# A change to a kernel

A Trainium2 kernel in Tile. Each change is traced through the code before it is run; then its result is given, and at the end why.

## The inputs

From the reference program:

~~~python
D_MODEL = 1024
BATCH = 1
SEQ = 128
DEPTH = 1
DEC_BATCH = 1
DEC_SEQ = 2048
PAST_LEN = 128
GRID_W = 64
MIX_WIDTH = D_MODEL
A_WIDTH = MIX_WIDTH // 2
B_WIDTH = MIX_WIDTH - A_WIDTH
HEAD_DIM = 64
A_HEADS = A_WIDTH // HEAD_DIM
DECAY_LORA = 64
ICLR_LORA = 64
IN_WIDTH = 4 * A_WIDTH + 4 * B_WIDTH
IN_SPLITS = tuple(int(s) for s in np.cumsum([A_WIDTH] * 4 + [B_WIDTH] * 3))
NORM_EPS = 1e-6
GN_EPS = 64e-5
kernel_name = "bidir_rwkv7_shortconv_hybrid_dit_step"
_drawn_inputs = setup_inputs
def setup_inputs(seed: int = 0) -> dict:
    key = jax.random.key(seed)
    ks = jax.random.split(key, 32)
    f32 = jnp.float32
    L = DEPTH
    def nrm(k, shape, s):
        return jax.random.normal(k, shape, f32) * s
    return {
        "x_prompt": nrm(ks[0], (BATCH, SEQ, D_MODEL), 1.0),
        "x_sample": nrm(ks[1], (DEC_BATCH, DEC_SEQ, D_MODEL), 1.0),
        "c": nrm(ks[2], (DEC_BATCH, D_MODEL), 1.0),
        "state_wkv": nrm(ks[3], (DEC_BATCH, DEPTH, 2, A_HEADS, HEAD_DIM, HEAD_DIM), 0.5),
        "c_ctx": nrm(ks[4], (D_MODEL,), 1.0),
        "w_ada": nrm(ks[5], (L, D_MODEL, 3 * D_MODEL), 0.5 * D_MODEL ** -0.5),
        "b_ada": nrm(ks[6], (L, 3 * D_MODEL), 0.02),
        "norm_g": 1.0 + nrm(ks[7], (L, D_MODEL), 0.02),
        "w_in": nrm(ks[8], (L, D_MODEL, IN_WIDTH), D_MODEL ** -0.5),
        "shift_mu": jax.random.uniform(ks[9], (L, 3, A_WIDTH), f32),
        "decay_w0": jax.random.uniform(ks[10], (L, 2, A_WIDTH), f32, -4.0, 1.0),
        "decay_down": nrm(ks[11], (L, 2, D_MODEL, DECAY_LORA), D_MODEL ** -0.5),
        "decay_up": nrm(ks[12], (L, 2, DECAY_LORA, A_WIDTH), 0.5 * DECAY_LORA ** -0.5),
        "iclr_bias": nrm(ks[13], (L, 2, A_WIDTH), 0.5),
        "iclr_down": nrm(ks[14], (L, 2, D_MODEL, ICLR_LORA), D_MODEL ** -0.5),
        "iclr_up": nrm(ks[15], (L, 2, ICLR_LORA, A_WIDTH), 0.5 * ICLR_LORA ** -0.5),
        "kk_scale": 0.85 + nrm(ks[16], (L, A_WIDTH), 0.05),
        "ka_scale": 1.0 + nrm(ks[17], (L, A_WIDTH), 0.05),
        "bonus_rk": nrm(ks[18], (L, A_WIDTH), 0.1),
        "gn_w": 1.0 + nrm(ks[19], (L, A_WIDTH), 0.02),
        "gn_b": nrm(ks[20], (L, A_WIDTH), 0.02),
        "conv_w": nrm(ks[21], (L, 3, B_WIDTH), 3.0 ** -0.5),
        "w_out": nrm(ks[22], (L, MIX_WIDTH, D_MODEL), MIX_WIDTH ** -0.5),
        "final_g": 1.0 + nrm(ks[23], (D_MODEL,), 0.02),
    }
def setup_inputs(seed=0):
    import zlib
    import numpy as np
    out = dict(_drawn_inputs(seed))
    spreads = {}
    factors = {'state_wkv': 8.0, 'gn_w': 8.0, 'gn_b': 8.0, 'final_g': 2.904}
    for name, (base, spread) in spreads.items():
        noise = np.random.default_rng([zlib.crc32(name.encode()), seed]).standard_normal(out[name].shape)
        drawn = base * np.exp(spread * noise) if base else spread * noise
        out[name] = __import__('jax').numpy.asarray(drawn.astype(out[name].dtype))
    for name, factor in factors.items():
        out[name] = (out[name] * factor).astype(out[name].dtype)
    return out
~~~

## The kernel

This version passes the check below. Parts that the changes do not touch are left out, as marked.

~~~python
import numpy as np
from contextlib import ExitStack
import concourse.bass as bass
from concourse import mybir
from concourse.masks import make_identity
F32 = mybir.dt.float32
F32R = mybir.dt.float32r
BF16 = mybir.dt.bfloat16
AF = mybir.ActivationFunctionType
ALU = mybir.AluOpType
PSUM = bass.MemoryType.PSUM
DRAM = bass.MemoryType.DRAM
NT = 2176
NCTX = 128
BLK = [(0, 384), (384, 384), (768, 384), (1152, 384), (1536, 384), (1920, 256)]
THIRD = [(0, 1), (2, 3), (4, 5)]
DEC = 0.6065306597126334
V_MU, V_W0, V_IB, V_KK, V_KA, V_RK, V_GW, V_GB, V_CW, V_NG, V_BSH, V_BSC, V_C, V_CC = (
    0, 12, 20, 28, 32, 36, 40, 44, 48, 60, 68, 76, 84, 92)
NV = 100
D_MU1, D_MUH, D_W0H, D_IBH, D_KA2, D_RKQ, D_GWH, D_GBH, D_CWH = 0, 12, 24, 32, 40, 44, 48, 52, 56
ND = 68
class Ctx:
    pass
def place(d, h):
    x = 1 - h if d == 0 else h
    return slice(x * 64, x * 64 + 64)
class Pool:
    def __init__(self, K, name, side, bufs=1, space=None):
        kw = dict(space=space) if space else {}
        self.cm = K.tc.tile_pool(name=name, bufs=bufs, side=side, reuse_waits="tile", **kw)
        self.tile = self.cm.__enter__().tile
    def close(self):
        self.cm.__exit__(None, None, None)
def phase1(K):
    nc, tc, A, S = K.nc, K.tc, K.A, K.S
    V, G, P, T = nc.vector, nc.gpsimd, nc.scalar, nc.tensor
    cp = Pool(K, "p1c", "left")
    wp = Pool(K, "p1w", "left", 2)
    hl = Pool(K, "p1h", "left", 2)
    tp = Pool(K, "p1t", "left")
    ca = Pool(K, "p1ca", "right")
    hr = Pool(K, "p1hr", "right")
    ta_ = Pool(K, "p1ta", "right")
    pmm = Pool(K, "pmm", "left", 5, PSUM)
    pax = Pool(K, "pax", "right", 3, PSUM)
    idt = cp.tile([128, 128], F32, name="idt")
    make_identity(nc, idt)
    vec = cp.tile([128, NV], F32, name="vec")
    nc.sync.dma_start(vec[:], A["vec"])
    ones = tp.tile([128, 128], F32, tag="pv", name="ones", bufs=1)
    nc.sync.dma_start(ones[:], A["cst"][:, 0:128])
    onr = cp.tile([128, 128], F32R, name="onr")
    V.tensor_copy(onr[:], ones[:])
    onf = cp.tile([128, 128], F32R, name="onf")
    V.tensor_scalar(onf[:], ones[:], 0.0, 1.0, ALU.mult, ALU.add)
    smask = ca.tile([128, 384], BF16, name="smask")
    eps = cp.tile([128, 1], F32, name="eps")
    V.memset(eps[:], 1e-6)
    nln2 = cp.tile([128, 1], F32, name="nln2")
    V.memset(nln2[:], -0.6931471805599453)
    dv = cp.tile([128, ND], F32, name="dv")
    def ts(o, i, s1, s2=None, o0=ALU.mult, o1=ALU.add, eng=V):
        if s2 is None:
            eng.tensor_scalar(o, i, s1, None, o0)
        else:
            eng.tensor_scalar(o, i, s1, s2, o0, o1)
# ... lines 68 to 75 left out
    def vcol(i):
        return vec[:, i:i + 1]
    def dcol(i):
        return dv[:, i:i + 1]
    def load_up():
        raw = ta_.tile([128, 2, 2, 512], F32, tag="x", name="upraw", bufs=1)
        for h in range(2):
            nc.sync.dma_start(raw[h * 64:h * 64 + 64], A["wup"].rearrange("n (d p) c -> p n d c", d=2))
        parts = ca.tile([128, 8, 512], F32R, tag="upx", name="ups")
        hi, lo = [parts[:, i:i + 4].rearrange("p (n d) c -> p n d c", d=2) for i in (0, 4)]
        for n in range(2):
            V.tensor_copy(hi[:, n], raw[:, n])
            V.tensor_tensor(lo[:, n], raw[:, n], hi[:, n].bitcast(F32), ALU.subtract)
            for d in range(2):
                up[n, d] = (hi[:, n, d], lo[:, n, d])
    kept = set()
    late = []
    def load_w(cb):
        w = wp.tile([128, 2, 8, 128], F32R, tag="w", name=f"w{cb}_{K.u()}", bufs=4)
        if cb in kept:
            nc.sync.dma_start(w[:].bitcast(F32), S["wsp"][cb])
            return w
        raw = wp.tile([128, 8, 128], F32, tag="wr", name=f"wr{cb}_{K.u()}", bufs=2)
        nc.sync.dma_start(raw[:], A["win"][cb])
        P.copy(w[:, 0], raw[:])
        V.tensor_tensor(w[:, 1], raw[:], w[:, 0].bitcast(F32), ALU.subtract)
        nc.sync.dma_start(S["wsp"][cb], w[:].bitcast(F32))
        kept.add(cb)
        return w
    def run(gen):
        for _ in gen:
            pass
    def make_h(j, x):
        t0, n = BLK[j]
        xt, rt = x
        hh = (hr if j in (0, 3) else hl).tile([128, 2, 8, 384], F32R, tag="h", name=f"h{j}")
        hs[j] = hh
        segs = [(0, 128, 1), (128, n, 0)] if j == 0 else [(0, n, 0)]
        for k in range(8):
# ... lines 115 to 117 left out
            for a, b, s in segs:
                c = slice(a, b)
                V.scalar_tensor_tensor(xt[:, k, c], xt[:, k, c], gs[:, k % 4, s:s + 1], rt[:, c], ALU.mult, ALU.mult)
                P.activation(hh[:, 0, k, c], xt[:, k, c], AF.Identity, bias=sh[:, k % 4, s:s + 1])
                V.scalar_tensor_tensor(hh[:, 1, k, c], xt[:, k, c], sh[:, k % 4, s:s + 1], hh[:, 0, k, c].bitcast(F32), ALU.add, ALU.subtract)
        yield 8
    def dense(w, hh, n, nm):
        ps = pmm.tile([128, 384], F32, tag="mm", name=f"mm{nm}_{K.u()}")
        products(ps, w, hh, n, range(8))
        return ps
    def products(ps, w, hh, n, ks):
        for k in ks:
            T.matmul(ps[:, :n], w[:, 0, k], hh[:, 0, k, :n], start=k == 0, stop=False)
            T.matmul(ps[:, :n], w[:, 0, k], hh[:, 1, k, :n], start=False, stop=False)
            K.dense = T.matmul(ps[:, :n], w[:, 1, k], hh[:, 0, k, :n], start=False, stop=k == 7).ins
    sc = cp.tile([128, 8, 2], F32, name="silu_c")
    th = tp.tile([128, 8, 2], F32, tag="silth", name="silth")
# ... lines 135 to 139 left out
    def load_x(j, pool=ta_, tag="x"):
        t0, n = BLK[j]
        xt = pool.tile([128, 8, 384], F32, tag=tag, name=f"x{j}")
        nc.sync.dma_start(xt[:, :, :n], A["xt"].rearrange("(k p) t -> p k t", p=128)[:, :, t0:t0 + n])
        return xt
    scp = cp.tile([128, 8, 32], F32, name="scp")
    G.memset(scp[:], 0.0)
    V.tensor_copy(scp[:, :, 0:2], sc[:])
    sel = cp.tile([128, 2], F32, name="sel")
    nc.sync.dma_start(sel[:], A["cst"][:, 512:514])
    def mod_rows(ps, wt, ks):
        for i, k in enumerate(ks):
            q = 32 * (k % 4)
            T.matmul(ps[q:q + 32, :], scp[:, k, :], wt[:, i, :], start=k < 4, stop=k >= 4)
    def parts_of(t_, n, nm, eng):
        hi = ta_.tile([128, 384], F32R, tag="hsh", name=f"hsh{nm}", bufs=1)
        lo = ta_.tile([128, 384], F32R, tag="vt", name=f"hsl{nm}", bufs=1)
        P.copy(hi[:, :n], t_[:, :n])
        eng.tensor_tensor(lo[:, :n], t_[:, :n], hi[:, :n].bitcast(F32), ALU.subtract)
        return hi, lo
    def part_sum(o, t_, n, nm, eng=G):
        hi, lo = parts_of(t_, n, nm, eng)
        ps = pax.tile([128, 384], F32, tag="ax", name=f"ps{nm}")
        T.matmul(ps[:, :n], o[:], hi[:, :n], start=True, stop=False)
        T.matmul(ps[:, :n], o[:], lo[:, :n], start=False, stop=True)
        return ps
    def norm(*a):
        run(norm_steps(*a))
        return xb[a[0]]
    def norm_steps(j, xt, eng=G):
        t0, n = BLK[j]
        acc = ta_.tile([128, 384], F32, tag="kk" if j == 1 else "nrm", name=f"ssq{j}", bufs=1)
        P.activation(acc[:, :n], xt[:, 0, :n], AF.Square)
        for k in range(1, 8):
            sq = ta_.tile([128, 384], F32, tag="t", name=f"sqx{j}_{k}", bufs=2)
# ... lines 175 to 178 left out
        ps = part_sum(onf, acc, n, f"q{j}", eng)
# ... lines 180 to 184 left out
    hsl = [hr.tile([128, 8, 512], F32, tag="h", name="wadas0")]
    hsl += [hl.tile([128, 12, 512], F32, tag="h", name=f"wadas{i}") for i in range(1, 3)]
# ... lines 187 to 190 left out
    def first_products(ws, ks):
        n = BLK[0][1]
        if ks[0] == 0:
            psf.extend(pmm.tile([128, 384], F32, tag="mm", name=f"mmf{i}_{K.u()}") for i in range(len(ws)))
        for ps, w in zip(psf[-len(ws):], ws):
            products(ps, w, hs[0], n, ks)
    psm = {}
    for i, b in enumerate((0, 2, 1, 3)):
        pr = pmm.tile([128, 512], F32, tag="mm", name=f"psrow{b}")
        for k2 in range(2):
            wt = hsl[i][:, k2 * 4:k2 * 4 + 4] if i < 3 else hsl[k2 + 1][:, 8:12]
            nc.sync.dma_start(wt, A["wada"][b][:, k2 * 4:k2 * 4 + 4])
            mod_rows(pr, wt, range(k2 * 4, k2 * 4 + 4))
        if i == 0:
# ... lines 205 to 210 left out
        rows = tp.tile([128, 512], F32, tag="pv", name=f"modrow{b}", bufs=1)
        V.tensor_copy(rows[:], pr[:])
        hf = b % 2
        if hf not in psm:
            psm[hf] = pax.tile([128, 8, 2], F32, tag="ax", name=f"psmod{hf}")
        for cb in range(4):
            T.matmul(psm[hf][:, b // 2 * 4 + cb, :], rows[:, cb * 128:(cb + 1) * 128], sel[:], start=True, stop=True)
        if b >= 2:
            gs = cp.tile([128, 4, 2], F32, name=f"gs{hf}")
            sh = cp.tile([128, 4, 2], F32, name=f"sh{hf}")
# ... lines 221 to 236 left out
    NRAW = 2
    rawl = [cp.tile([128, 6, 66], F32, name=f"rawl{i}") for i in range(NRAW)]
    rawc = [cp.tile([128, 130], F32, name=f"rawc{i}") for i in range(1)]
# ... lines 240 to 245 left out
    NPP = 1
    pp = [[ca.tile([128, 6, 65], F32, name=f"pp{d}_{i}") for i in range(NPP)] for d in range(2)]
# ... lines 248 to 250 left out
    carry = cp.tile([128, 2, 3, 64], F32, name="vcarry")
    cnt = dict(raw=0, rawc=0, pp=0)
    def rot(lst, key):
        i = cnt[key]
        cnt[key] = i + 1
        return lst[i % len(lst)]
    def lat_off(j):
        return 128 if j == 0 else 0
    def shifted(ps, j, mi, g, nm, bufs=2):
        t0, n = BLK[j]
        lo = lat_off(j)
        R = (n - lo) // 64
        rp = rot(rawl, "raw")
        P.copy(rp[:, :R, 1:65], ps[:, lo:n].rearrange("p (r c) -> p r c", c=64))
        q1 = tp.tile([128, 384], F32, tag="q1", name=f"q1{nm}_{K.u()}", bufs=2)
        P.activation(q1[:, :n], ps[:, :n], AF.Identity, scale=dcol(D_MU1 + mi * 4 + g))
        s = tp.tile([128, 384], F32, tag="sh", name=f"sh{nm}_{K.u()}", bufs=2)
        G.tensor_tensor(s[:, lo:n].rearrange("p (r c) -> p r c", c=64), rp[:, :R, 0:64], rp[:, :R, 2:66], ALU.add)
        if lo:
            rc = rot(rawc, "rawc")
            P.copy(rc[:, 1:129], ps[:, 0:128])
            V.tensor_tensor(s[:, 0:128], rc[:, 0:128], rc[:, 2:130], ALU.add)
        o = ta_.tile([128, 384], F32, tag="or" if nm == "v" else f"o{nm}", name=f"o{nm}_{K.u()}", bufs=bufs)
        V.scalar_tensor_tensor(o[:, :n], s[:, :n], dcol(D_MUH + mi * 4 + g), q1[:, :n], ALU.mult, ALU.add)
        return o
    def spill(name, g, j, t_, nm):
        t0, n = BLK[j]
        nc.sync.dma_start(S[name][g * 128:(g + 1) * 128, t0:t0 + n], t_[:, :n])
    pcsum = {}
    npair = [0, 0]
    spare = []
    def pair():
        npair[0] += 1
        nm = f"pair{npair[0]}"
        if late and npair[0] % 2:
            return wp.tile([128, 2, 384], F32, tag="wr", name=nm, bufs=2)
        return ta_.tile([128, 2, 384], F32, tag="sp", name=nm, bufs=2)
    def spill2(d, k, g, j, t_):
        t0, n = BLK[j]
        nc.sync.dma_start(S[f"ops{d}"][k:k + 2, g * 128:(g + 1) * 128, t0:t0 + n].rearrange("k p t -> p k t"), t_[:, :, :n])
    def staging(t_):
        npair[1] += 1
        if len(late) == 1:
            return wp.tile([128, 384], F32, tag="wr", name=f"stage{npair[1]}", bufs=2)
        if late:
            k = npair[1] % 8 * 384
            return spare[0][:, k:k + 384]
        return t_
    def triangles(g, j, todo):
        t0, n = BLK[j]
        nch, c0 = n // 64, t0 // 64
        ps = [pax.tile([128, 6, 64], F32, tag="ax", name=f"psA{g}_{j}_{x[0]}") for x in todo]
        for u in range(nch):
            us = slice(u * 64, u * 64 + 64)
            for h in range(2):
                r = slice(h * 64, h * 64 + 64)
                for p_, (d, al, be, _) in zip(ps, todo):
                    x, y = (be, al) if d == 0 else (al, be)
                    T.matmul(p_[place(d, h), u, :], x[r, us], y[r, us], start=True, stop=True)
        for p_, (d, _, _, t_) in zip(ps, todo):
            o = t_[:, :].rearrange("p (k u i) -> p k u i", k=2, i=32)
            P.copy(o[:, :, :nch], p_[:, :nch].rearrange("p u (k i) -> p k u i", k=2))
            for r in (slice(32, 64), slice(96, 128)):
                K.mark = P.copy(o[r, 0, :nch], p_[r, :nch, 32:64]).ins
            nc.sync.dma_start(S["at"][d, g, c0:c0 + nch].rearrange("u s b j i -> (s b j) u i"), o[:, 0, :nch])
            nc.sync.dma_start(S["lo"][d, g * 128:g * 128 + 128, c0:c0 + nch], o[:, 1, :nch])
    def mixA(g, j, ws, hh, lw, pre):
        t0, n = BLK[j]
        nch = n // 64
        c0, pc0 = t0 // 64, BLK[j - j % 2][0] // 64
        if j % 2 == 0:
            pcsum[g] = tp.tile([128, 2, 12], F32, tag="pcs", name=f"pcs{g}_{j}", bufs=2)
        pcs = pcsum[g]
        tl = lambda tag, b=1: (tp if tag == "sg" else ta_).tile([128, 384], F32, tag=tag, name=f"{tag}_{g}_{j}_{K.u()}", bufs=b)
        wk, wr_ = ws
        psk, psr = pre or (None, None)
        kS = shifted(psk or dense(wk, hh, n, "k"), j, 1, g, "k", 1)
        sq = tl("sq")
        P.activation(sq[:, :n], kS[:, :n], AF.Square, scale=vcol(V_KK + g))
        pss = part_sum(onr, sq, n, f"s{g}_{j}")
        n2 = sq
        V.tensor_scalar(n2[:, :n], pss[:, :n], 1e-24, None, ALU.max)
        V.reciprocal(n2[:, :n], n2[:, :n])
        kk = tl("kk")
# ... lines 335 to 337 left out
        rS = shifted(psr or dense(wr_, hh, n, "r"), j, 0, g, "r", 1)
        kds, todo = [], []
        for d in range(2):
            cs = slice(g * 128, g * 128 + 128)
            def lup(which):
                ps = pmm.tile([128, 384], F32, tag="mm", name=f"up{which}_{K.u()}")
                hi, lo = up[which, d]
                x = lw[which * 2 + d]
                T.matmul(ps[:, :n], hi[:, cs], x[:, :n], start=True, stop=False)
                T.matmul(ps[:, :n], lo[:, cs], x[:, :n], start=False, stop=True)
                return ps
            psw = lup(0)
# ... lines 350 to 358 left out
            c3 = c[:, :n].rearrange("p (a b) -> p a b", b=64)
            P.activation(pt[:, :nch, 1 - d:65 - d], c3, AF.Exp)
            P.activation(c[:, :n], c[:, :n], AF.Exp, bias=nln2[:], scale=-1.0)
            psa = lup(1)
# ... lines 363 to 366 left out
            al, rh = ar[:, d], ar[:, 1 - d]
            V.tensor_tensor(v3(al), v3(kk), pt[:, :nch, d:64 + d], ALU.mult)
            V.tensor_tensor(v3(rh), v3(rS), pt[:, :nch, 1 - d:65 - d], ALU.mult)
            spill2(d, 2 * d, g, j, ar)
            G.tensor_copy(pcs[:, d, c0 - pc0:c0 - pc0 + nch], pt[:, :nch, 64 - 64 * d])
            kd = tl("kd", 2)
            P.activation(kd[:, :n], ta[:, :n], AF.Identity, bias=dcol(D_KA2 + g), scale=vcol(V_KA + g))
# ... lines 374 to 379 left out
            spill2(d, 2 - 2 * d, g, j, kb)
            todo.append((d, al, be, staging(ta)))
            if not late or d:
                triangles(g, j, todo)
                todo = []
            kds.append(kd)
        if j % 2:
            nc.sync.dma_start(S["pc"][g * 128:(g + 1) * 128, :, pc0:c0 + nch], pcs[:, :, :c0 + nch - pc0])
        bs = kds[0]
        V.tensor_tensor(bs[:, :n], kds[0][:, :n], kds[1][:, :n], ALU.add)
        V.scalar_tensor_tensor(bs[:, :n], bs[:, :n], dcol(D_RKQ + g), rS[:, :n], ALU.mult, ALU.mult)
        psb = part_sum(onr, bs, n, f"b{g}_{j}")
        bsum = tl("bsum", 2)
        P.copy(bsum[:, :n], psb[:, :n])
        return bsum
    def gateA(g, j, ws, hh, bsum):
        t0, n = BLK[j]
        nch = n // 64
        tl = lambda tag, b=1: (tp if tag == "sg" else ta_).tile([128, 384], F32, tag=tag, name=f"{tag}_{g}_{j}_{K.u()}", bufs=b)
        wv, wg = ws
        vS = shifted(dense(wv, hh, n, "v"), j, 2, g, "v", 1)
        psv = pax.tile([128, 3, 128], F32, tag="ax", name=f"psv{g}_{j}")
        for i in range(n // 128):
            T.transpose(psv[:, i, :], vS[:, i * 128:(i + 1) * 128], idt[:])
        vt = (wp if late else ta_).tile([128, 3, 128], F32, tag="wr" if late else "vt", name=f"vt{g}_{j}", bufs=2 if late else 1)
        c0 = 1 if lat_off(j) else 0
        if c0:
            P.copy(vt[:, 0], psv[:, 0])
        heads = lambda x: x[:, c0:n // 128].rearrange("p i (h c) -> p i h c", h=2)
        m = n // 128 - c0
        mn = ta_.tile([128, 3, 2], F32, tag="vmean", name=f"vmean{g}_{j}", bufs=1)
        V.tensor_reduce(mn[:, :m], heads(psv), mybir.AxisListType.X, ALU.add)
        V.scalar_tensor_tensor(heads(vt), mn[:, :m].unsqueeze(3).broadcast_to((128, m, 2, 64)), -1.0 / 64, heads(psv), ALU.mult, ALU.add)
        for i in range(2):
            nc.sync.dma_start(S["vt"][g, :, t0 // 64 + i:t0 // 64 + nch:2], vt[i * 64:i * 64 + 64, :nch // 2])
        psg = dense(wg, hh, n, "g")
        tg = tl("sg", 2)
# ... lines 417 to 424 left out
    def convB(g, j, ws, hh):
        t0, n = BLK[j]
        lo = lat_off(j)
        R = (n - lo) // 64
# ... lines 429 to 431 left out
        ct = tp.tile([128, 384], F32, tag="q1", name=f"ct{g}_{j}", bufs=2)
        P.copy(ct[:, :n], psc[:, :n])
        psu = dense(wu, hh, n, "u")
        cw = [dcol(D_CWH + i * 4 + g) for i in range(3)]
        def taps(o, prev, mid, nxt):
            ts(o, mid, cw[1])
            if prev is not None:
                V.scalar_tensor_tensor(o, prev, cw[0], o, ALU.mult, ALU.add)
            if nxt is not None:
                V.scalar_tensor_tensor(o, nxt, cw[2], o, ALU.mult, ALU.add)
        o = tp.tile([128, 7, 64], F32, tag="ob", name=f"ob{g}_{j}", bufs=2)
# ... lines 443 to 453 left out
        pv = tp.tile([128, 8, 64], F32, tag="pv", name=f"pv{g}_{j}", bufs=1)
# ... lines 455 to 471 left out
    def gateB(g, j, ws, hh, conv):
        o, oc, back, m = conv
        t0, n = BLK[j]
        lo = lat_off(j)
        R = (n - lo) // 64
# ... lines 477 to 479 left out
        sg = tp.tile([128, 384], F32, tag="sg", name=f"sgb{g}_{j}", bufs=2)
# ... lines 481 to 483 left out
        bsv = tp.tile([128, 7, 64], F32, tag="pv", name=f"bsv{g}_{j}", bufs=1)
        dst = S["mixT"][512 + g * 128:640 + g * 128]
        if lo:
            V.tensor_tensor(oc, oc, sg[:, 0:128], ALU.mult)
            V.tensor_tensor(oc, oc, psb[:, 0:128], ALU.mult)
            nc.sync.dma_start(dst[:, 0:128], oc)
        V.tensor_tensor(bsv[:, 1:1 + R, :], r3(sg[:, lo:n]), r3(psb[:, lo:n]), ALU.mult)
        if g >= 2:
# ... lines 492 to 497 left out
        tok = t0 + lo - 64 * back
        nc.sync.dma_start(dst[:, tok:tok + 64 * m], o[:, :m, :])
    def gate_rows():
        for b in range(2):
            pr = pmm.tile([128, 512], F32, tag="mm", name=f"psgr{b}")
            for k2 in range(4):
                wt = wp.tile([128, 2, 512], F32, tag="wr", name=f"wgate{b}{k2}", bufs=2)
                nc.sync.dma_start(wt[:], A["wada"][4 + b][:, k2 * 2:k2 * 2 + 2])
                mod_rows(pr, wt, (k2 * 2, k2 * 2 + 1))
                yield
            rows = tp.tile([128, 512], F32, tag="pv", name=f"gaterow{b}", bufs=1)
            P.copy(rows[:], pr[:])
            yield
            yield
            pg = pmm.tile([2, 512], F32, tag="mm", name=f"psgate{b}")
            T.matmul(pg[:], sel[:], rows[:], start=True, stop=True)
            gr = tp.tile([2, 512], F32, tag="pv", name=f"gate{b}", bufs=1)
            nc.sync.dma_start(gr[:], A["bgate"][:, b * 512:(b + 1) * 512].broadcast_to((2, 512)))
            V.tensor_tensor(gr[:], pg[:], gr[:], ALU.add)
            nc.sync.dma_start(S["gate"][:, b * 512:(b + 1) * 512], gr[:])
    up = {}
    def lora_down(j, wd, wi, pre):
        n = BLK[j][1]
        nm = j % 2
        lw = [ta_.tile([128, 384], F32R, tag=f"lw{i}_{nm}", name=f"lw{i}_{j}") for i in range(4)]
        for which, (w, fn) in enumerate(((wd, AF.Tanh), (wi, AF.Copy))):
            ps = pre[which] if pre else dense(w, hs[j], n, f"l{which}")
            f = tp.tile([128, 384], F32, tag="q1", name=f"lf{which}_{j}", bufs=2)
            P.activation(f[:, :n], ps[:, :n], fn)
            for d in range(2):
                a, b = slice(d * 64, d * 64 + 64), slice(64 - d * 64, 128 - d * 64)
                t_ = lw[which * 2 + d]
                V.tensor_copy(t_[a, :n], f[a, :n])
                V.tensor_tensor(t_[b, :n], f[a, :n], t_[a, :n].bitcast(F32), ALU.subtract)
        return lw
    def coming(j, j2):
        yield from norm_steps(j, load_x(j))
        yield from make_h(j, xb[j])
        yield from norm_steps(j2, load_x(j2))
    for t3, js in enumerate(THIRD):
        wd, wi = wlora if t3 == 0 else (load_w(32), load_w(33))
        lws, pre, conv, sums = {}, {}, {}, {}
        if t3:
            late.append(t3)
        more = coming(*THIRD[t3 + 1]) if t3 < 2 else iter(())
        WA, WB = ((4, 0), (8, 12)), ((20, 24), (28, 16))
        early = gate_rows() if t3 == 0 else iter(())
        def prepare(j):
            if j not in hs:
                if t3 == 0:
                    pre[0] = psf[2:]
                    mraw = ta_.tile([128, 384], F32, tag="t", name="smaskraw", bufs=2)
                    nc.sync.dma_start(mraw[:], A["cst"][:, 128:512])
                    V.tensor_copy(smask[:], mraw[:])
                run(make_h(j, xb[j]))
            lws[j] = lora_down(j, wd, wi, psf[:2] if j == 0 else None)
# ... lines 554 to 580 left out
        def partB(g, j, h, wb):
            if h == 0:
                conv[g, j] = convB(g, j, wb, hs[j])
            else:
                gateB(g, j, wb, hs[j], conv.pop((g, j)))
# ... lines 586 to 589 left out
        if t3 == 2:
            spare.append(ta_.tile([128, 3072], F32, tag="x", name="stages", bufs=1))
            early = K.ahead1(hr.tile([128, 6144], F32, tag="h", name="inv"))
# ... lines 593 to 607 left out
        for _ in early:
# ... lines 609 to 634 left out
SCR = {}
# ... lines 636 to 638 left out
NST = 17
LA = 3
ROUND = "f b L L S u b S b S S U S T U S L S B S L B B".split()
ROUND_END = "f b L L u S b S b S U S T U S L L S B S B B S".split()
def phase2(K):
    nc, tc, A, S = K.nc, K.tc, K.A, K.S
    V, G, P, T = nc.vector, nc.gpsimd, nc.scalar, nc.tensor
    D = nc.sync.dma_start
    B = Ctx()
    O = Ctx()
# ... lines 649 to 651 left out
    H = (slice(0, 64), slice(64, 128))
    def setup_first():
        O.r0 = Pool(K, "p2r0", "right")
        O.rI = Pool(K, "p2rI", "right")
        O.fg = Pool(K, "p2fg", "right")
        O.pm = Pool(K, "p2m", "right", 2, PSUM)
        O.p2 = None
        one = O.r0.tile([128, 706], F32, name="consts")
        D(one[:], A["one"])
        B.mF = one[:, 0:256].rearrange("p (i t) -> p i t", t=128)
        B.mE, B.mG = [one[:, k:k + 128].rearrange("p (i t) -> p i t", t=64) for k in (256, 384)]
        B.I2, B.idt, B.hm = one[:, 512:576], one[:, 576:704], one[:, 704:706]
        B.ops, B.low = {}, {}
        stage_place(O.r0, 0)
        B.hold = [O.r0.tile([128, 2, 8, 64], F32, tag=f"o2{d}", name=f"o2{d}", bufs=1) for d in range(2)]
        B.fg = [O.fg.tile([128, 2, 3, 2, 8, 64], F32, name=f"fg{d}") for d in range(2)]
        for d in range(2):
            for x in range(2):
                for h in range(2):
                    V.tensor_copy(B.fg[d][H[h], x, 0, h], B.I2[H[h]].unsqueeze(1).broadcast_to((64, 8, 64)))
        B.zb = O.r0.tile([128, 2, 8, 64], F32, tag="zb", name="zb", bufs=1)
    def stage_place(pool, i):
        B.ops[i] = [pool.tile([128, 2, 8, 64], F32, tag=f"o{i}{d}", name=f"o{i}{d}", bufs=1) for d in range(2)]
        B.low[i] = pool.tile([128, 2, 8, 32], F32, tag=f"a{i}", name=f"a{i}", bufs=1)
    def spare(name, dt, tag):
        pool = O.rI if tag == "ab" else O.l1 if tag[:2] in ("ab", "o1", "o3") else O.r0
        return pool.tile([128, 1024], dt, tag=tag, name=name, bufs=1)
    def setup_rest():
        D = P.dma_start
# ... lines 681 to 685 left out
        vec = cp.tile([128, 4], F32, name="vec2")
        D(vec[:], A["vec"][:, V_GW:V_GW + 4])
        B.gwh = cp.tile([128, 4], F32, name="gwh")
        V.tensor_scalar(B.gwh[:], vec[:], 0.5, None, ALU.mult)
        B.geps = cp.tile([128, 1], F32, name="geps")
        V.memset(B.geps[:], 64e-5)
        B.pc = cp.tile([64, 2, 8, 34], F32, name="pc")
        for d in range(2):
            D(B.pc[:, d], S["pc"][:, d].rearrange("(e c) n -> c e n", c=64))
        for i in (1, 3):
            stage_place(O.l1, i)
        B.ops[2] = B.hold
        B.low[2] = O.l1.tile([128, 2, 8, 32], F32, tag="a2", name="a2", bufs=1)
    def ps_tile(shape, name):
        O.n += 1
        if O.pm is not None and (O.n % 5 < 2 or O.p2 is None):
            return O.pm.tile(shape, F32, tag="m", name=name)
        return O.p2.tile(shape, F32, tag="s", name=name)
    def copy(dst, src, negate=False):
        if negate:
            P.activation(dst, src, AF.Copy, scale=-1.0)
        else:
            P.copy(dst, src)
    def behind(r, ins):
        if ins is not None:
            tc.add_manual_dep(r.ins, ins.name, mybir.DependencyInfo(mybir.DependencyClass.NoSync, mybir.DependencyReason.DATA), reason="order")
    def mm(*a, **k):
        r = T.matmul(*a, start=True, stop=True, **k)
        K.first = r.ins
        if O.line:
            behind(r, O.last)
            O.last = r.ins
    def tr(*a):
        r = T.transpose(*a)
        if O.line:
            behind(r, O.last)
            O.last = r.ins
    def tl(shape, tag, b, pool=None, dt=F32):
        return (pool or O.l0).tile(shape, dt, tag=tag, name=f"{tag}_{K.u()}", bufs=b)
# ... lines 725 to 729 left out
    def half(g, n):
        h = n if g.d == 0 else 1 - n
        return slice(h * 4, h * 4 + 4)
    def partL(s, after=None):
        st = Ctx()
        st.g = []
        st.low = B.low[s % (LA + 1)]
        for gi, (d, units, blk) in enumerate(stages[s]):
            g = Ctx()
            st.g.append(g)
            g.d, g.units, g.blk = d, units, blk
            g.ops = B.ops[s % (LA + 1)][d]
            src = S[f"ops{d}"][0:4:3]
            if blk is None:
                for k in range(2):
                    D(g.ops[:, k].rearrange("p (g u) t -> p g (u t)", u=2), src[k, :, 0:128].rearrange("(g p) t -> p g t", p=128))
            else:
                p, c0 = units[0]
                D(g.ops[:].rearrange("p k u t -> p k (u t)"), src[:, p * 128:(p + 1) * 128, c0 * 64:(c0 + 8) * 64].rearrange("k p t -> p k t"))
        for gi, g in enumerate(st.g):
            src = S["lo"][g.d]
            if g.blk is None:
                D(st.low[:, gi].rearrange("r (p u) i -> r p (u i)", u=2), src[:, 0:2].rearrange("(p r) u i -> r p (u i)", r=128))
            else:
                p, c0 = g.units[0]
                behind(D(st.low[:, gi], src[p * 128:p * 128 + 128, c0:c0 + 8]), after)
        return st
    def partI(s, after=None):
        if s < 6:
            ab = B.hold[s % 2][:].rearrange("p k u t -> p (k u t)").rearrange("p (j i) -> p j i", i=32)
        else:
            ab = tl([128, 32, 32], "ab2" if s % 2 else "ab", 1, O.l1 if s % 2 else O.rI)
        load_I(s, ab, after or O.scaled)
        solve(s, ab, tl([128, 16, 32], "zt", 2, O.rI), tl([128, 512], "ztmp", 1, O.rI), tl([128, 16], "dgp", 1, O.rI), O.solved)
    def ahead1(x):
        ab = [x[:, k * 1024:k * 1024 + 1024].rearrange("p (j i) -> p j i", i=32) for k in range(2)]
        zt = [x[:, 2048 + k * 512:2560 + k * 512].rearrange("p (a b) -> p a b", b=32) for k in range(2)]
        for _ in range(4):
            yield
        for k in range(2):
            load_I(k, ab[k], K.mark)
        yield
        for k in range(2):
            for _ in range(2):
                yield
            solve(k, ab[k], zt[k], x[:, 5120:5632], x[:, 5632:5648], K.mark)
            yield
    def load_I(s, ab, after):
        for gi, (d, units, blk) in enumerate(stages[s]):
            for h in range(2):
                dst = ab[h * 64 + gi * 32:h * 64 + gi * 32 + 32].rearrange("p j i -> p (j i)")
                if blk is None:
                    src = S["at"][d, :, 0:2].rearrange("p u s b j i -> p (u s b) (j i)")
                else:
                    src = S["at"][d, units[0][0], units[0][1]:units[0][1] + 8].rearrange("u s b j i -> (u s b) (j i)")
                behind(D(dst, src), after)
    def solve(*a):
        for _ in solve_steps(G, *a):
            pass
    def solve_steps(eng, s, ab, zt, tmp, dg, after):
# ... lines 790 to 798 left out
        for m in range(15):
# ... lines 800 to 803 left out
            for r in range(2):
                last = eng.tensor_tensor(zt[:, :kn, j + 2:32], zt[:, :kn, j + 2:32], tv[:, :, r], ALU.subtract).ins
            if m % 4 == 0:
                yield
# ... lines 808 to 810 left out
    def by_vector(s, d):
        x = [B.fg[d][:, k, 2].rearrange("p h u t -> p (h u t)") for k in range(2)]
        ab = x[0].rearrange("p (j i) -> p j i", i=32)
        load_I(s, ab, K.dense)
        yield
        yield from solve_steps(V, s, ab, x[1][:, 0:512].rearrange("p (a b) -> p a b", b=32), x[1][:, 512:1024],
                               O.rI.tile([128, 16], F32, tag="dgv", name=f"dgv{s}", bufs=1), K.dense)
    def first_states(g, D):
        for u, (p, c) in enumerate(g.units):
            if g.blk is None and c == g.d:
                G.memset(g.sv[0:64, u], 0.0)
            elif g.blk is not None and c == (2 if g.d == 0 else 33):
                D(g.sv[0:64, u], S["sti"][:, g.d, 2 * p:2 * p + 2, :])
    def center_states():
        x = O.rI.tile([64, 16, 64], F32, tag="ab", name="st0", bufs=1)
        D(x[:], A["st0"].rearrange("k d h v -> k (d h) v"))
        mn = O.rI.tile([64, 16], F32, tag="dgp", name="st0mean", bufs=1)
        V.tensor_reduce(mn[:], x[:], mybir.AxisListType.X, ALU.add)
        V.tensor_scalar(mn[:], mn[:], -1.0 / 64, None, ALU.mult)
        V.tensor_tensor(x[:], x[:], mn[:].unsqueeze(2).broadcast_to((64, 16, 64)), ALU.add)
        D(S["sti"].rearrange("k d h v -> k (d h) v"), x[:])
    def load_v(dst, units, D):
        p, c0 = units[0]
        if p == units[-1][0]:
            D(dst.rearrange("t u h v -> t u (h v)"), S["vt"][p, :, c0:c0 + 8])
        else:
            D(dst.rearrange("t (g u) h v -> t g (u h v)", u=2), S["vt"][:, :, 0:2].rearrange("g t u c -> t g (u c)"))
    def load_half(g, us, D):
        p, c0 = g.units[us.start]
        src = S[f"ops{g.d}"][1:3]
        for h in range(2):
            dst = B.fg[g.d][H[h], :, g.op, h, us].rearrange("c k u t -> c k (u t)")
            if g.blk is not None:
                D(dst, src[:, p * 128 + h * 64:p * 128 + h * 64 + 64, c0 * 64:(c0 + 4) * 64].rearrange("k c t -> c k t"))
            else:
                for k in range(2):
                    D(dst[:, k].rearrange("c (g t) -> c g t", t=128), src[k, :, 0:128].rearrange("(g h c) t -> h c g t", h=2, c=64)[h][:, p:p + 2])
    def states(s, st):
        D = nc.sync.dma_start if s else P.dma_start
        for g in st.g:
            g.sv = tl([128, 8, 2, 64], "sv", 4)
            load_v(g.sv[64:128], g.units, D)
            first_states(g, D)
    def partW(s, st):
        D = nc.sync.dma_start if s else P.dma_start
        for g in st.g:
            g.E, g.F = [], []
            g.op = 1 + s % 2
            g.io = slice(0, g.op + 1, g.op)
            g.gs, g.fs = B.fg[g.d][:, 0], B.fg[g.d][:, 1]
        for n in range(2):
            for g in st.g:
                load_half(g, half(g, n), D)
            if n == 0:
                if s:
                    states(s, st)
                st.zc = tl([128, 16, 32], "zc", 1, O.r0)
                for h in range(2):
                    D(st.zc[h:128:2], S["zt"][s][h].rearrange("u s b q i -> (s b q) u i"))
            def product(k, x, nm):
                ps = [ps_tile([128, 4, 128], f"ps{nm}{s}_{gi}_{n}") for gi in range(2)]
                for i in range(4):
                    for gi, g in enumerate(st.g):
                        u = half(g, n).start + i
                        for h in range(2):
                            mm(ps[gi][place(g.d, h), i, :].rearrange("p (b t) -> p b t", b=2), g.ops[H[h], k, u, :], B.fg[g.d][H[h], x, g.io, h, u])
                return ps
            ps = product(0, 1, "F")
            for gi, g in enumerate(st.g):
                g.F.append(tl([128, 4, 128], "F", 4, O.r0))
                V.tensor_tensor(g.F[n][:], ps[gi][:], B.mF[:, g.d].unsqueeze(1).broadcast_to((128, 4, 128)), ALU.mult)
            yield
            ps = product(1, 0, "G")
            for gi, g in enumerate(st.g):
                us = half(g, n)
                for h in range(2):
                    r = place(g.d, h)
                    V.tensor_tensor(g.gs[H[1 - h], g.op, h, us], ps[gi][r, :, 64:128], B.mG[r, g.d].unsqueeze(1).broadcast_to((64, 4, 64)), ALU.mult)
                    copy(g.gs[H[1 - h], 0, h, us], ps[gi][r, :, 0:64])
            yield
    def partU(s, st):
        zr = tl([128, 16, 32], "zr", 1, O.r0)
        r = V.transpose(zr[:].rearrange("p u i -> p (u i)"), st.zc[:].rearrange("p u i -> p (u i)"))
        behind(r, O.scaled)
        yield
        pu = ps_tile([128, 16, 32], f"psU{s}")
        rows = [(slice(sl * 64, sl * 64 + 32), slice(sl * 64 + 32, sl * 64 + 64)) for sl in range(2)]
        for u in range(16):
            for r0, r1 in rows:
                mm(pu[r1, u, :], st.low[r0, u // 8, u % 8], zr[r0, u, :])
        for r0, r1 in rows:
            copy(zr[r1], pu[r1])
        yield
        pw = ps_tile([128, 16, 32], f"psW{s}")
        for u in range(16):
            for r0, r1 in rows:
                mm(pw[r0, u, :], zr[r1, u, :], st.zc[r1, u, :])
        zf = B.zb[:].rearrange("p d u c -> p (d u) c")
        for j in range(2):
            P.activation(zf[:, :, j * 32:j * 32 + 32], st.zc[:], AF.Identity, scale=B.hm[:, j:j + 1])
        for r0, r1 in rows:
            copy(zf[r0, :, 32:64], pw[r0], True)
        yield
    ynew = {}
    held = {}
    pend = []
    def partB(s, st):
        for n in range(2):
            px = [ps_tile([128, 4, 128], f"psX{s}_{gi}_{n}") for gi in range(2)]
            for i in range(4):
                for gi, g in enumerate(st.g):
                    u = half(g, n).start + i
                    for h in range(2):
                        r = place(g.d, h)
                        mm(px[gi][H[1 - h], i, :], B.zb[r, gi, u, :], g.F[n][r, i, :])
            for gi, g in enumerate(st.g):
                for h in range(2):
                    copy(g.fs[H[1 - h], g.io, h, half(g, n)], px[gi][H[1 - h]].rearrange("p u (b t) -> p b u t", b=2), True)
            yield
            for h2 in range(2):
                for gi, g in enumerate(st.g):
                    if h2 == 0:
                        g.E.append(tl([128, 4, 2, 128], "E", 4))
                    us = half(g, n)
                    k = (h2 if g.d == 0 else 1 - h2) * 2
                    lt, rt = (g.fs, g.gs) if g.d == 0 else (g.gs, g.fs)
                    pe = ps_tile([128, 2, 2, 128], f"psE{s}_{gi}_{n}{h2}")
                    for i in range(2):
                        u = us.start + k + i
                        for hd in range(2):
                            for x in range(2):
                                mm(pe[H[x], i, hd, :].rearrange("p (b t) -> p b t", b=2), lt[:, x * g.op, hd, u], rt[:, g.io, hd, u])
                    to = lambda c: g.E[n][:, k:k + 2, :, c].rearrange("p a b c -> p (a b) c")
                    of = lambda c: pe[:].rearrange("p a b c -> p (a b) c")[:, :, c]
                    V.tensor_tensor(to(H[1]), of(H[1]), B.mE[:, g.d].unsqueeze(1).broadcast_to((128, 4, 64)), ALU.mult)
                    copy(to(H[0]), of(H[0]))
                yield
    def partS(s, st, nxt):
        sp = {}
        for i in range(8):
            for gi, g in enumerate(st.g):
# ... lines 952 to 954 left out
                u = u if d == 0 else 7 - u
                p, c = g.units[u]
                lastc = c == ((1 if d == 0 else 0) if ctx else (33 if d == 0 else 2))
                sv = g.sv
# ... lines 959 to 962 left out
                if i % 4 == 0:
                    sp[gi] = O.pS.tile([128, 4, 2, 64], F32, tag="S", name=f"psS{s}_{gi}_{i}")
                for hd in range(2):
                    for x in H:
                        mm(sp[gi][x, q, hd, :], g.E[n][:, k, hd, x], sv[:, u, hd, :])
                if not (lastc and not ctx):
                    if ctx and lastc:
# ... lines 970 to 979 left out
                    r = V.tensor_tensor(dst, sp[gi][0:64, q], B.pc[0:64, d, 2 * p:2 * p + 2, c:c + 1].broadcast_to((64, 2, 64)), ALU.mult)
                    O.scaled = r.ins
                    if ctx and lastc:
                        D(S["nst"][:, d, 2 * p:2 * p + 2, :], so[:])
                if i % 4 == 3:
                    outputs(g.units[0][0], g.blk, m, sp[gi])
            yield
    def outputs(p, blk, m, ps):
        y, there = ynew.setdefault((p, blk), (None, []))
        if y is None:
            y = tl([128, 4, 128], "y", 5)
            ynew[p, blk] = y, there
        r = slice(m * 64, m * 64 + 64)
        src = ps[64:128].rearrange("p q h v -> p q (h v)")
        if m in there:
            V.tensor_tensor(y[r], src, y[r], ALU.add)
        else:
            copy(y[r], src)
        there.append(m)
        if len(there) == 4:
            ynew.pop((p, blk))
            pend.append(finish(p, blk, y))
    def finish(p, blk, y):
        t0 = NCTX + 512 * blk if blk is not None else 0
        sg = tl([128, 512], "sg", 1)
        if blk is None:
            parts = [(pp_, slice(pp_ * 128, pp_ * 128 + 128)) for pp_ in range(4)]
        else:
            parts = [(p, slice(0, 512))]
        def fetch(nm, t_):
            if blk is None:
                D(t_[:].rearrange("p (g t) -> p g t", t=128), S[nm][:, 0:128].rearrange("(g p) t -> p g t", p=128))
            else:
                D(t_[:], S[nm][p * 128:(p + 1) * 128, t0:t0 + 512])
        fetch("sg", sg)
        heads = lambda x: x.rearrange("p q (h v) -> p (q h) v", h=2)
# ... lines 1016 to 1048 left out
        K.mixed[blk] = K.mixed.get(blk, 0) + 1
        yield
    sts = {}
    K.mixed = {}
# ... lines 1053 to 1056 left out
        B.back = O.solved
# ... lines 1058 to 1074 left out
        for _ in vec:
            pass
        B.bb = bb
    def main():
# ... lines 1079 to 1082 left out
        bb = B.bb
        O.line = True
        next(bb)
        sts[2] = partL(2, K.first)
# ... lines 1087 to 1091 left out
        for s in range(NST):
# ... lines 1093 to 1096 left out
            own, bb = bb, partB(s + 1, sts[s + 1]) if more else nil
            todo = [pend.pop(0) for _ in range(len(pend) if s > NST - 4 else min(1, len(pend)))]
            if s == NST - 3:
                O.pm.close()
# ... lines 1101 to 1103 left out
            if s == NST - 1:
                run(own)
                O.line = False
                O.fg.close()
                run(tail)
                tail = K.tail()
                for f in todo:
                    run(f)
            gens = dict(L=W, b=own, u=uu, U=uu, B=bb, S=partS(s, st, sts.get(s + 1)))
            for c in (ROUND if s < NST - 2 else ROUND_END if more else "S" * 8):
                if c == "f":
                    for f in todo:
                        for _ in range(3):
                            next(f, None)
                elif c == "T":
                    for f in todo:
                        run(f)
                else:
# ... lines 1122 to 1136 left out
    K.early, K.main, K.spare, K.ahead1 = early, main, spare, ahead1
# ... lines 1138 to 1141 left out
    one = np.ones((64, 64), np.float32)
    m = np.ones((128, 6, 128), np.float32)
    row, col = r[:, None], r[None, :]
# ... lines 1145 to 1154 left out
def phase3(K):
    nc, tc, A, S = K.nc, K.tc, K.A, K.S
    V, G, P, T = nc.vector, nc.gpsimd, nc.scalar, nc.tensor
    D = nc.sync.dma_start
    O = Ctx()
    wk = {}
    CONV, ATT = (4, 5, 6, 7), (0, 1, 2, 3)
    TILES = [5, 6, 7, 8, 9, 10, 11, 12, 0, 13, 14, 15, 16, 1, 2, 3, 4]
    AHEAD = TILES[:2]
    z0 = {}
    def load_raw(k):
        raw = O.r.tile([128, 1024], F32, tag="raw", name=f"woraw{k}", bufs=2)
        D(raw[:], A["wout"][k * 128:(k + 1) * 128, :])
        return raw
    def load_k(k, hi, lo, eng, raw=None):
        copy = P.copy if raw is None else G.tensor_copy
        raw = raw or load_raw(k)
        copy(hi[:], raw[:])
        eng.tensor_tensor(lo[:], raw[:], hi[:].bitcast(F32), ALU.subtract)
        wk[k] = (hi, lo)
    def load_m(pool, i, ks, b, copy=P.copy, eng=V):
        t0 = i * 128
        a = "c" if ks is CONV else "a"
        mx = O.r.tile([128, 4, 128], F32, tag="raw", name=f"mx{a}{i}", bufs=2)
        D(mx[:], S["mixT"].rearrange("(k p) t -> p k t", p=128)[:, ks[0]:ks[0] + 4, t0:t0 + 128])
        mh = pool.tile([128, 4, 128], F32R, tag=f"mh{a}", name=f"mh{a}{i}", bufs=b)
        ml = pool.tile([128, 4, 128], F32R, tag=f"ml{a}", name=f"ml{a}{i}", bufs=b)
        copy(mh[:], mx[:])
        eng.tensor_tensor(ml[:], mx[:], mh[:].bitcast(F32), ALU.subtract)
        return mh, ml
    def products(ps, ms, cs, ks, start, stop):
        mh, ml = ms
        for n, k in enumerate(ks):
            hi, lo = wk[k]
            T.matmul(ps[:], mh[:, n], hi[:, cs], start=start and n == 0, stop=False)
            T.matmul(ps[:], mh[:, n], lo[:, cs], start=False, stop=False)
            T.matmul(ps[:], ml[:, n], hi[:, cs], start=False, stop=stop and n == 3)
    HALF = [slice(0, 512), slice(512, 1024)]
    def weights():
        O.r = Pool(K, "p3r", "left")
        O.pr = Pool(K, "p3pr", "right", 2, PSUM)
        O.pu = O.pr
        O.raw = [load_raw(k) for k in CONV[:2]]
    def ahead():
        yield
        for n, k in enumerate(CONV):
            load_k(k, *[K.spare(f"wo{a}{k}", F32R, f"o{k - 3}{m}") if n < 2 else O.r.tile([128, 1024], F32R, name=f"wo{a}{k}") for m, a in enumerate("hl")], G, O.raw[n])
# ... lines 1202 to 1204 left out
        for i in AHEAD:
# ... lines 1206 to 1208 left out
            for h in range(2):
                ps = O.pr.tile([128, 512], F32, tag="u", name=f"psa{i}_{h}")
# ... lines 1211 to 1213 left out
    def tail():
        O.l = Pool(K, "p3l", "right")
        for k in ATT:
            load_k(k, *[K.spare(f"wo{a}{k}", F32R, ("o00", "o01", "o30", "o31", "zb")[k * 2 + n]) if k * 2 + n < 5 else O.l.tile([128, 1024], F32R, name=f"wo{a}{k}") for n, a in enumerate("hl")], G)
        gb = O.l.tile([128, 2, 1024], F32, name="gb")
        for s in range(2):
            D(gb[:, s], S["gate"][s:s + 1, :].broadcast_to((128, 1024)))
        fg = O.l.tile([128, 1024], F32, name="fg")
        D(fg[:], A["fg"].broadcast_to((128, 1024)))
        eps = O.l.tile([128, 1], F32, name="eps3")
        V.memset(eps[:], 1e-6)
        yield
        def tl(shape, tag, i, dt=F32, b=2):
            return O.l.tile(shape, dt, tag=tag, name=f"{tag}{i}", bufs=b)
        for i in TILES:
# ... lines 1229 to 1239 left out
            for n, cs in enumerate(HALF):
                ps = O.pu.tile([128, 512], F32, tag="u", name=f"psu{i}_{cs.start}")
# ... lines 1242 to 1258 left out
    def rest(gen):
        O.pl = Pool(K, "p3pl", "left", 6, PSUM)
        O.pu = O.pl
        for _ in gen:
            pass
        for p in (O.pl, O.pr, O.l, O.r):
            p.close()
    K.weights, K.ahead, K.tail, K.rest = weights, ahead, tail, rest
def layout3(I):
    f = lambda n: np.asarray(I[n], np.float32)
    return dict(wout=np.ascontiguousarray(f("w_out")[0]), bgate=np.ascontiguousarray(f("b_ada")[:, 2048:]),
                fg=np.ascontiguousarray(f("final_g")[None]))
def build(nc, tc, A, outs):
    K = Ctx()
    K.nc, K.tc, K.A = nc, tc, A
    n = [0]
    def u():
        n[0] += 1
        return n[0]
    K.u = u
    K.S = dict(outs)
# ... lines 1280 to 1287 left out
def kernel(**inputs):
# ... lines 1289 to 1291 left out
    L = {**layout(inputs), **layout2(inputs), **layout3(inputs)}
    nc = _bacc.Bacc("TRN2", target_bir_lowering=False, num_devices=1)
    arrays = {f"in_{k}": v for k, v in L.items()}
    A = {k: nc.dram_tensor(f"in_{k}", v.shape, F32, kind="ExternalInput").ap() for k, v in L.items()}
    outs = {"y": nc.dram_tensor("out_y", (NT, 1024), F32, kind="ExternalOutput").ap(),
            "nst": nc.dram_tensor("out_nst", (64, 2, 8, 64), F32, kind="ExternalOutput").ap()}
# ... lines 1298 to 1303 left out
~~~

## The check

Each version is built for the chip and then run in the instruction-level simulator with its race detector on. The run must end, and the outputs must be finite and agree with the reference within bounds. A version can fail by a data race, a semaphore race, a deadlock, NaN or inf, wrong values, a read of memory that it has not written, or a refusal by the build. The simulator fills memory that was never written with NaN and refuses most reads of bytes that still belong to an earlier tile. Tile gives a tile its slot at its first write; tiles of one tag take their slots in the order in which the code first writes them, while other ready work may be reordered; a deadlock over slots is found when the kernel is built.

## Change 1, to the kernel above

~~~diff
--- before.py
+++ after.py
@@ -299,21 +299,33 @@
     def triangles(g, j, todo):
         t0, n = BLK[j]
         nch, c0 = n // 64, t0 // 64
-        ps = [pax.tile([128, 6, 64], F32, tag="ax", name=f"psA{g}_{j}_{x[0]}") for x in todo]
+        split = 3 - len(todo)
+        m = nch // split
+        ps = [[pax.tile([128, 6 // split, 64], F32, tag="ax", name=f"psA{g}_{j}_{x[0]}_{k}") for k in range(split)] for x in todo]
         for u in range(nch):
             us = slice(u * 64, u * 64 + 64)
+            k = u % split
             for h in range(2):
                 r = slice(h * 64, h * 64 + 64)
                 for p_, (d, al, be, _) in zip(ps, todo):
                     x, y = (be, al) if d == 0 else (al, be)
-                    T.matmul(p_[place(d, h), u, :], x[r, us], y[r, us], start=True, stop=True)
+                    T.matmul(p_[k][place(d, h ^ k), u // split, :], x[r, us], y[r, us], start=True, stop=True)
         for p_, (d, _, _, t_) in zip(ps, todo):
             o = t_[:, :].rearrange("p (k u i) -> p k u i", k=2, i=32)
-            P.copy(o[:, :, :nch], p_[:, :nch].rearrange("p u (k i) -> p k u i", k=2))
-            for r in (slice(32, 64), slice(96, 128)):
-                K.mark = P.copy(o[r, 0, :nch], p_[r, :nch, 32:64]).ins
-            nc.sync.dma_start(S["at"][d, g, c0:c0 + nch].rearrange("u s b j i -> (s b j) u i"), o[:, 0, :nch])
-            nc.sync.dma_start(S["lo"][d, g * 128:g * 128 + 128, c0:c0 + nch], o[:, 1, :nch])
+            at, low = S["at"][d, g, c0:c0 + nch], S["lo"][d, g * 128:g * 128 + 128, c0:c0 + nch]
+            for k in range(split):
+                q = slice(k, nch, split)
+                P.copy(o[:, :, q], p_[k][:, :m].rearrange("p u (k i) -> p k u i", k=2))
+                for r in (slice(32, 64), slice(96, 128)):
+                    K.mark = P.copy(o[r, 0, q], p_[k][r, :m, 32:64]).ins
+                if k == 0:
+                    nc.sync.dma_start(at[q].rearrange("u s b j i -> (s b j) u i"), o[:, 0, q])
+                    nc.sync.dma_start(low[:, q], o[:, 1, q])
+                else:
+                    for x in range(2):
+                        rx, ry = slice(x * 64, x * 64 + 64), slice(64 - x * 64, 128 - x * 64)
+                        nc.sync.dma_start(at[q, x].rearrange("u b j i -> (b j) u i"), o[ry, 0, q])
+                        nc.sync.dma_start(low[rx, q], o[ry, 1, q])
     def mixA(g, j, ws, hh, lw, pre):
         t0, n = BLK[j]
         nch = n // 64
~~~

### Trace

1. The diff is one hunk, in `triangles`.
- `split = 3 - len(todo)`, `m = nch // split`: new counts.
- `ps` becomes `split` tiles per entry of `todo`, pool `pax`, tag "ax", shape `[128, 6 // split, 64]`.
- The matmul writes `p_[k][place(d, h ^ k), u // split, :]` with `k = u % split`.
- ScalarE copies run per `k` into `o[:, :, q]`, `q = slice(k, nch, split)`; `K.mark` is set per `k`.
- The DMAs to `S["at"]` and `S["lo"]` are cut by `q`; for `k == 1` four DMAs swap the partition halves.

2. Values of `split`. The caller has `if not late or d: triangles(g, j, todo); todo = []`. In the first third `late` is empty, so each call has one entry: `split = 2`. This covers j = 0, 1, with n = 384, nch = 6, m = 3. With `late` set, the call comes only at d = 1 with two entries: `split = 1`, k = 0, `h ^ 0 = h`, `q = slice(0, nch, 1)`, m = nch, shape `[128, 6, 64]`. That path emits the old instructions, including j = 5 with nch = 4. The changed behaviour is confined to j = 0, 1, where 6 divides by 2.

3. Matmul loop, split = 2, d = 0. `place(0, x)` gives slice((1−x)·64, …).
- u=0, k=0: h=0 writes ps0[64:128, 0]; h=1 writes ps0[0:64, 0].
- u=1, k=1: h=0, h^k=1, writes ps1[0:64, 0]; h=1 writes ps1[64:128, 0].
- u=2: ps0 slot 1 as u=0. u=3: ps1 slot 1.
- u=5: ps1 slot 2; 5 // 2 = 2 < 3, in bounds.
For d = 1, `place(1, x)` is slice(x·64, …): ps0 takes h=0 in 0:64; ps1 takes h=0 in 64:128. Every tile gets both halves in slots 0..2, so the full read `p_[k][:, :3]` meets only written bytes. Each matmul has `start=True, stop=True`, nothing accumulates, and a clear of written-bits leaves data in place.

4. Do two row tiles write one bank and quadrant? The Trainium skill, PSUM — Partial Sum Buffer, says that TensorE writes from different row tiles of one tiling mode into one bank × quadrant raise the collision error, and it quotes a guide that forbids different row tiles the same bank at the same time. Row tile is `r`, set by h. In ps0 with d = 0, rows 0:64 always write partitions 64:128 and rows 64:128 always write 0:64. In ps1 rows 0:64 always write 0:64, rows 64:128 always 64:128. Within one tile a quadrant belongs to one row tile only, because h ^ k is a one-to-one map for fixed k, and the tile is fixed by k. ps0 and ps1 are live together and so hold different banks. The stricter bank-wide reading concerns the pair h=0, h=1 of one u in one bank on disjoint quadrants; that pair is the same kind as before the change, and the measured collision is stated per quadrant. No new row-tile pair shares a quadrant.

5. Slots of "ax". `pax` has 3 bufs, each one bank; a tile of 3·64·4 = 768 bytes fits in 2048. A split-2 call takes two slots, the same number as the late call. Which other "ax" tiles can be live? In `mixA`, `pss` is read by `V.tensor_scalar(n2…, pss…)` before the d loop, and `psb` is written after it. `psv` in `gateA` is read inside `gateA`. `psm[hf]` belongs to the prologue; its readers are left out, as is the interleaving with `norm_steps`, and neither is judged here. Order of first writes for one g, j: pss, ps0(d0), ps1(d0), ps0(d1), ps1(d1), psb. ps1(d0) can need a slot while ps0(d0) is held: two of three. ps0's release needs its matmuls up to u=4, written in the code after ps1's first write at u=1, so both may be held at once; three slots allow that with one spare. ps0(d1) takes the third or waits on the copies of d0, which depend on nothing from d1. No cycle appears in the printed lines.

6. Copies into `o`. `o` is `p (k u i)` of 384 columns: 2 × 6 × 32. `o[:, :, q]` with q = 0,2,4 or 1,3,5 has shape [128, 2, 3, 32], u step 64 elements; the source rearranges `[128, 3, 64]` to [128, 2, 3, 32]. Shapes agree. The fix-up `o[r, 0, q]` is [32, 3, 32], source `p_[k][r, :3, 32:64]` likewise. The rows 32:64 and 96:128 are the upper 32 rows of each half, symmetric under the swap, so ps1 gets the same treatment per head. All steps stay inside the partition. ScalarE may read PSUM and write SBUF. Its neighbours: the k=1 copies write columns u odd, while the k=0 DMAs read u even. The bytes are disjoint; a coarse tracker would only add a wait.

7. Contents in DRAM. Old layout: partition half s of `o` goes to `at[u, s]` and to `lo` rows s·64, where s = half given by `place(d, h)`. For k=0 that holds unchanged. For k=1 head h sits in `place(d, 1−h)`, the opposite half. The loop writes `at[q, x]` from `o[ry, 0, q]` with `ry = slice(64 - x*64, 128 - x*64)`: x=0 reads 64:128, x=1 reads 0:64. Check d=0, h=0: the old destination is s=1; in ps1 it lies in 0:64, and x=1 reads 0:64. Check d=1, h=0: old s=0; in ps1 it lies in 64:128, and x=0 reads 64:128. `low[rx, q]` from `o[ry, 1, q]` follows the same map. The swap undoes itself exactly.

8. DMA operands. `at` has dims u s b j i; `at[q, x]` leaves u b j i, and `(b j)` merges to 64 as `(s b j)` merged to 128. Striding u by 2 touches no merged dim. The last dim i is contiguous, 32 fp32 on both sides. The SBUF side takes partitions from dim 0 only, starting at 0 or 64; dtypes are equal, so the SP queue needs no cast. Descriptors: 64 × 3 per DMA. Coverage: k=0 writes u even for both s; k=1 writes u odd for x = 0, 1. All six chunks × both halves are written once, with no overlap between the six DMAs.

9. Readers and reuse. `load_I` reads `S["at"]` and `partL` reads `S["lo"]` over ranges now written by several DMAs. The declaration of these scratch tensors is left out; Tile tracks each DMA's access as it did the single one, and each new DMA addresses the same tensors through slices. `o` is `staging(ta)`, which returns `ta` itself when `late` is empty; its release waits on all six DMAs. The write to `o` follows the read `P.activation(kd…, ta…)` on ScalarE, tracked on the tile. `K.mark` is used by `ahead1` at t3 == 2, where it comes from split-1 calls. No wait is removed.

10. Weighing. No fault is certain. The late path is unchanged, the indices stay in bounds, and the data lands where it did. The riskiest new access is the swapped matmul output in ps1, closed by `p_[k][place(d, h ^ k), u // split, :]` keeping one row tile per quadrant per tile, and by `ry` restoring the halves. Lesser risks are a slot deadlock on "ax" through lines left out and a build refusal of the strided slices. The forecast is a pass.

Verdict before the run: it passes the check (chance of passing: 88 in 100).

### Result

The version passed the check. It also gave the right result on a Trainium2 chip.

## Why change 1 passed

A near version failed with a data race:

~~~text
PsumBankConflict: PSUM bank conflict (core 0): PE WRITE(psA0_2_0_0_4188) and the earlier PE WRITE(psA0_2_0_0_4188) both use PSUM bank 7, partitions 0-31, and nothing orders them: the earlier instruction is PE instruction #2177 and engine PE is only synchronized with PE instructions through #2148. PSUM collision: two Tensor Engine matmuls from different row tiles (stationary operands at SBUF partitions 64 and 0, tiling mode 64x64) write the same PSUM bank quadrant (partitions 0-63 and 0-63) without ordering. The PE array runs different row tiles of one tiling mode concurrently; on trn2 this is NRT error 1004 (PSUM_COLLISION) at 4 or more fp32 columns per matmul and silently wrong sums at 1-2  [cut]
~~~

From that version to this one (the hunks that bear on the fault; 2 others are left out):

~~~diff
--- before.py
+++ after.py
@@ -23,6 +23,6 @@
 class Ctx:
     pass
-def place(d, h, c=0):
-    x = (1 - h if d == 0 else h) ^ (c & 1)
+def place(d, h):
+    x = 1 - h if d == 0 else h
     return slice(x * 64, x * 64 + 64)
 class Pool:
@@ -305,11 +305,13 @@
         for u in range(nch):
             us = slice(u * 64, u * 64 + 64)
+            k = u % split
             for h in range(2):
                 r = slice(h * 64, h * 64 + 64)
                 for p_, (d, al, be, _) in zip(ps, todo):
                     x, y = (be, al) if d == 0 else (al, be)
-                    T.matmul(p_[u % split][place(d, h, c0 + u), u // split, :], x[r, us], y[r, us], start=True, stop=True)
+                    T.matmul(p_[k][place(d, h ^ k), u // split, :], x[r, us], y[r, us], start=True, stop=True)
         for p_, (d, _, _, t_) in zip(ps, todo):
             o = t_[:, :].rearrange("p (k u i) -> p k u i", k=2, i=32)
+            at, low = S["at"][d, g, c0:c0 + nch], S["lo"][d, g * 128:g * 128 + 128, c0:c0 + nch]
             for k in range(split):
                 q = slice(k, nch, split)
@@ -317,6 +319,12 @@
                 for r in (slice(32, 64), slice(96, 128)):
                     K.mark = P.copy(o[r, 0, q], p_[k][r, :m, 32:64]).ins
-            nc.sync.dma_start(S["at"][d, g, c0:c0 + nch].rearrange("u s b j i -> (s b j) u i"), o[:, 0, :nch])
-            nc.sync.dma_start(S["lo"][d, g * 128:g * 128 + 128, c0:c0 + nch], o[:, 1, :nch])
+                if k == 0:
+                    nc.sync.dma_start(at[q].rearrange("u s b j i -> (s b j) u i"), o[:, 0, q])
+                    nc.sync.dma_start(low[:, q], o[:, 1, q])
+                else:
+                    for x in range(2):
+                        rx, ry = slice(x * 64, x * 64 + 64), slice(64 - x * 64, 128 - x * 64)
+                        nc.sync.dma_start(at[q, x].rearrange("u b j i -> (b j) u i"), o[ry, 0, q])
+                        nc.sync.dma_start(low[rx, q], o[ry, 1, q])
     def mixA(g, j, ws, hh, lw, pre):
         t0, n = BLK[j]
~~~

The place most open to failure is the PSUM write in `triangles`. The deciding rule comes from the Trainium skill, PSUM — Partial Sum Buffer, and the message agrees with it: TensorE writes from different row tiles of one tiling mode into one bank × quadrant collide unless something orders them.

The near version placed outputs by `place(d, h, c0 + u)`, flipping the halves with chunk parity on every call. For j = 2 `late` is set, `split` is 1 and all chunks of one d share one tile. There c0 = 768 // 64 = 12. With d = 0, chunk u=0 sends h=1 (rows 64:128) to partitions 0:64, and u=1 sends h=0 (rows 0:64) to the same partitions. This fits the message: `psA0_2_0_0`, stationary operands at partitions 64 and 0, both writing 0-63. It is likely that pair; the message gives no u.

This version writes `p_[k][place(d, h ^ k), u // split, :]` with `k = u % split`. The index that flips the halves also picks the tile, so each tile keeps one row tile per quadrant, and `split = 1` gives k = 0, the old placement. The `ry` DMAs swap odd chunks back in `S["at"]` and `S["lo"]`. The chip run also gave the right result.

The trace in hindsight. Step 4 decided it, with step 2: h ^ k is one-to-one for fixed k, and the late path has k = 0. The near version failed on that late path, where its flip did not follow the tile. Step 8's count of 64 × 3 descriptors per DMA is false for the two k = 0 DMAs, which span 128 partitions and so have 128 × 3; nothing rested on it.

Steps 5 and 9 rested partly on left-out lines (the readers of `psm`, the interleaving with `norm_steps`, the scratch declarations). The pass settles the "ax" slot deadlock and the build's acceptance of the strided slices. The bank-wide reading left open in step 4 did not trip the checker, whose message speaks of quadrants, and the chip run gave the right result.

To carry over. When a change makes the output partitions of row-tiled matmuls depend on a loop index, list for each PSUM tile, on every value of the split count, which row tile writes each quadrant. Where an index swaps the output quadrants of two row tiles of one tiling mode, it must also select the PSUM bank (here by selecting the tile), unless something orders the writes.
